# A change to a kernel

A Trainium2 kernel in raw Bass for eight cores. Each change is traced through the code before it is run; then its result is given, and at the end why.

## The inputs

From the reference program:

~~~python
D_MODEL = 2048
BATCH = 1
SEQ = 8192
DEPTH = 1
DEC_BATCH = 4
DEC_SEQ = 2048
HEAD_DIM = 128
N_HEADS_A = 8
N_KV_A = 2
N_HEADS_B = 8
D_A = N_HEADS_A * HEAD_DIM
D_KV_A = N_KV_A * HEAD_DIM
D_B = N_HEADS_B * HEAD_DIM
D_MIX = D_A + D_B
D_IN = D_A + 2 * D_KV_A + D_A + 4 * D_B
N_META = 16
GRID_W = 64
WIN_R_MAX = 8
WIN_C = 16
Q_BLOCK = 128
ROPE_THETA = 10000.0
EPS = 1e-6
def setup_inputs(seed: int = 0) -> dict:
    key = jax.random.key(seed)
    ks = jax.random.split(key, 12)
    f32 = jnp.float32
    return {
        "x_prompt": jax.random.normal(ks[0], (BATCH, SEQ, D_MODEL), f32),
        "x_sample": jax.random.normal(ks[1], (DEC_BATCH, DEC_SEQ, D_MODEL), f32),
        "meta_tokens": jax.random.normal(ks[2], (N_META, D_MODEL), f32),
        "norm_w": 1.0 + 0.02 * jax.random.normal(ks[3], (DEPTH, D_MODEL), f32),
        "w_in": jax.random.normal(ks[4], (DEPTH, D_MODEL, D_IN), f32) * D_MODEL ** -0.5,
        "q_norm_a": 1.0 + 0.02 * jax.random.normal(ks[5], (DEPTH, HEAD_DIM), f32),
        "k_norm_a": 1.0 + 0.02 * jax.random.normal(ks[6], (DEPTH, HEAD_DIM), f32),
        "q_norm_b": 1.0 + 0.02 * jax.random.normal(ks[7], (DEPTH, HEAD_DIM), f32),
        "k_norm_b": 1.0 + 0.02 * jax.random.normal(ks[8], (DEPTH, HEAD_DIM), f32),
        "rpb": 0.1 * jax.random.normal(ks[9], (DEPTH, N_HEADS_B, 2 * WIN_R_MAX - 1, 2 * WIN_C - 1), f32),
        "w_out": jax.random.normal(ks[10], (DEPTH, D_MIX, D_MODEL), f32) * D_MIX ** -0.5,
    }
~~~

## The kernel

This version passes the check below. Parts that the changes do not touch are left out, as marked.

~~~python
import contextlib
import numpy as np
import concourse.bass as bass
import concourse.mybir as mybir
from concourse.bass_utils import run_bass_kernel_spmd
F32 = mybir.dt.float32
BF16 = mybir.dt.bfloat16
ACT = mybir.ActivationFunctionType
ALU = mybir.AluOpType
AX = mybir.AxisListType
D = 2048
HD = 128
NEG = -30000.0
EPS = 1e-6
NCORES = 8
META = 12
G_QA, G_ZA, G_QB, G_KB, G_VB, G_ZB, G_OUT = 0, 6, 10, 14, 18, 22, 26
C_KV = 1024
SEQS = (
    {"tag": "p", "slots": 12, "own": 2, "nk": 64, "cls": (0, 1, 2, 2, 2, 2, 3, 4), "ncls": 5,
     "kts": [list(range(b, b + 5)) for b in range(8)]},
    {"tag": "s", "slots": 10, "own": 0, "nk": 16, "cls": (0, 1, 2, 2, 2, 2, 2, 2), "ncls": 3,
# ... lines 23 to 25 left out
    def __init__(self):
        self.steps, self.cnt, self.n = [], {}, {}
    def num(self, name):
        self.n[name] = self.n.get(name, 0) + 1
        return self.n[name] - 1
    def get(self, name):
        return self.cnt.get(name, 0)
    def add(self, kind, it, **incs):
        s = dict(it)
        s["kind"], s["at"] = kind, dict(self.cnt)
        for name, by in incs.items():
            self.cnt[name] = self.cnt.get(name, 0) + by
        self.steps.append(s)
def pipe(items, stages):
    n = len(items)
    for t in range(n + max(d for d, _ in stages)):
        for d, fn in stages:
            if 0 <= t - d < n:
                fn(items[t - d])
        yield
def vpos(seq, c):
    return (c + 51) % 64 if c < seq["nk"] else 64
def make_plan():
    P = Plan()
    groups = []
    for _ in SEQS:
        for hp in range(4):
# ... lines 53 to 56 left out
    def cast(g):
        P.add("cast", {"g": g}, dcast=16)
        cast_at[g] = P.get("dcast")
    hold = [True]
    def issue():
        if len(loaded) < len(groups):
            i = len(loaded) % (4 if len(loaded) < 4 else 2)
            g = groups[len(loaded)]
            P.add("wl", {"g": g, "slot": i, "cast": cast_at.get(g)}, **{f"dw{i}": 16})
            loaded.append((i, P.get(f"dw{i}")))
    used = [0]
    def next_w(g):
        while not hold[0] and len(loaded) < used[0] + 2 and len(loaded) < len(groups):
            issue()
        assert groups[used[0]] == g
        used[0] += 1
        return loaded[used[0] - 1]
# ... lines 74 to 76 left out
    def load(it):
        if it.get("src"):
            it["x"] = P.num("x")
            P.add("load", {**it, "bias_free": free["pr"][0]}, **{f"dxf{it['x'] % 2}": 16})
    def sq(it):
        if it.get("src"):
            P.add("sq", {**it, "pv_free": r_free[0]["pv"] if "vt" in it else P.get("pv")}, xst=3)
    def sc(it):
        if it.get("src"):
            P.add("sc", it, xb=1)
    def tr(it):
        if it.get("src"):
            it["pair"] = P.num("pair") % 2
            P.add("tr", it, xtr=1)
            it["xtr"] = P.get("xtr")
    def trev_a(it):
        if it.get("src"):
            P.add("trev", {**it, "chunks": (0, 8)})
            it["chunks"] = (8, 16)
    def trev(it):
        if it.get("src"):
            P.add("trev", {**it, "pfree": it.get("pfree", P.get("proj"))}, **{f"pr{it['pair']}": 1})
            xT[it["slot"]] = (f"pr{it['pair']}", P.get(f"pr{it['pair']}"))
    def pj(it):
        if it.get("first"):
            it["grp"]["w"] = next_w(it["grp"]["g"])
        it["pu"] = P.num("u") % 2
        P.add("pj", {**it, "w": it["grp"]["w"], "xT": xT.get(it.get("slot"))}, proj=1)
        it["proj"] = P.get("proj")
    def ev(it):
        pu = it["pu"]
        if it["what"] == "qk":
            it["k"] = P.num("k")
        if it["what"] == "z":
            P.add("zev", it, **{f"ev{pu}": 1})
        else:
            P.add("ev", it, **{f"ev{pu}": 1})
        it["ev"] = (f"ev{pu}", P.get(f"ev{pu}"))
    def rope(it):
        if it.get("rope"):
            it["r"] = P.num("rope") % 4
            it["bex_free"] = r_free[0]["bex"]
            P.add("rope", it, **{f"drope{it['r']}": 16})
            it["rope_at"] = P.get(f"drope{it['r']}")
    def kst(it):
        if it["what"] == "qk":
            P.add("kst", it, qst=4, qp={0: 1, 1: 4}.get(it["g"], 0))
            it["qst"], it["qp"] = P.get("qst"), P.get("qp")
    def qtok(it):
        if it["what"] == "qk":
            P.add("qtok", it, qr=1 if it["g"] == 0 else 0, qt=1)
    def qtr(it):
        if it["what"] == "qk":
            P.add("qtr", it, ttr=1)
            it["ttr"] = P.get("ttr")
    def qcp(it):
        if it["what"] == "qk":
            P.add("qcp", it, tcp=1)
    def kv(it):
        it["pu"] = P.num("u") % 2
        it["k"] = P.num("k")
        it["r_free"] = dict(r_free[0] if it["t"] < 13 else P.cnt)
        for name in ("sc", "pv", "xtr", "asc"):
            it["r_free"][name] = it["r_free"].get(name, 0)
        P.add("kv", {**it, "xT": xT[it["slot"]]}, proj=1)
        it["proj"] = P.get("proj")
    def vev(it):
        P.add("vev", it, vev=1)
        it["vev"] = P.get("vev")
    def kev(it):
        P.add("kev", it, **{f"ev{it['pu']}": 1})
        it["ev"] = (f"ev{it['pu']}", P.get(f"ev{it['pu']}"))
    marks = {"out": 0, "aproj": 0}
    r_free = [{}]
    free = {"sc": [0, 0], "pv": [0, 0], "xtr": [0, 0], "pr": [(0, 0), (0, 0)]}
    def bproj(seq, hp, by_tile=False):
        P.add("ones_b", {"hp": hp, "pv_at": P.get("pv")})
        own, n = seq["own"], seq["slots"]
        items = []
        for name, g, slots in (("KBT", G_KB, list(range(n)) + [META]), ("VBE", G_VB, list(range(n)) + [META]),
                               ("QTB", G_QB, range(own, own + 8)), ("ZGB", G_ZB, range(own, own + 8))):
            grp = {"g": g + hp}
            for i, slot in enumerate(slots):
                items.append({"dst": name, "slot": slot, "grp": grp, "first": i == 0, "hp": hp, "j": i if name[0] in "QZ" else slot,
                              "what": {"K": "qk", "Q": "qk", "V": "v", "Z": "z"}[name[0]], "g": {"K": 3, "Q": 2}.get(name[0], 0) if name[0] in "KQ" else None,
                              "sc_free": free["sc"][hp % 2], "pv_free": free["pv"][hp % 2], "xtr_free": free["xtr"][hp % 2]})
        if by_tile:
            n = seq["slots"] + 1
            items = [it for pair in zip(items[:n], items[n:2 * n]) for it in pair] + items[2 * n:]
            yield from pipe(items, [(6, qtr), (0, pj), (4, qtok), (1, ev), (1, kst), (6, qcp)])
            return
        yield from pipe(items, [(3, qtr), (0, pj), (1, ev), (1, kst), (2, qtok), (3, qcp)])
    def bias(seq, hp):
        P.add("bias", {"hp": hp, "tag": seq["tag"], "ncls": seq["ncls"], "pr": free["pr"][hp % 2], "out": marks["out"]}, **{f"dbias{hp % 2}": 16})
    def battn(seq, hp, gen, inside, after):
# ... lines 172 to 174 left out
        for n, it in enumerate(items):
            it.update(ready)
            it["pv_free"] = pv0 + max(0, n - 2)
        def bs(it):
            it["pair"] = P.num("pair") % 2
            it["i"] = P.num("b")
            P.add("bs", it, sc=1)
            it["sc"] = P.get("sc")
        def badd(it):
            P.add("badd", it, **{f"pr{it['pair']}": 1})
            it["add"] = (f"pr{it['pair']}", P.get(f"pr{it['pair']}"))
        def bexp(it):
            P.add("bexp", it, bex=1)
            it["bex"] = P.get("bex")
        def bpv(it):
            P.add("bpv", it, pv=1)
            it["pv"] = P.get("pv")
        def bfin(it):
            P.add("bfin", it, rl=1, og=1)
# ... lines 194 to 200 left out
            next(gen, None)
        free["sc"][hp % 2], free["pv"][hp % 2] = P.get("sc"), P.get("pv")
        free["pr"][hp % 2] = (P.get("pr0"), P.get("pr1"))
        o = {"src": "ZGB", "hp": hp, "pair": P.num("pair") % 2, "pfree": marks["out"]}
        P.add("tr", {**o, "og": P.get("og")}, xtr=1)
        o["xtr"] = P.get("xtr")
        P.add("trev", o, **{f"pr{o['pair']}": 1})
        free["xtr"][hp % 2] = P.get("xtr")
    def kvphase(seq):
        nk = seq["nk"]
        items = []
        for t in range(nk + 1):
            it = {"t": t, "np": 128 if t < nk else 16, "what": "qk", "g": 1, "dst": "KAT", "tag": seq["tag"], "rope": (seq["tag"], t), "vt": vpos(seq, t)}
            if t == nk and seq["tag"] == "p":
                it.update(src=("p", META), slot=10 + t % 2, plain=True)
            elif t == nk:
                it["slot"] = META
            elif seq["tag"] == "p":
                it.update(src=("xall", t), slot=10 + t % 2, plain=True)
            elif t < 10:
                it["slot"] = t
            else:
                it.update(src=("rest", t - 10), slot=8 + t % 2)
            items.append(it)
        yield from pipe(items, [(0, load), (3, tr), (5, vev), (3, trev), (5, kev), (2, rope), (5, kst), (2, sc), (1, sq), (6, qtok),
                                (7, qtr), (7, qcp), (4, kv)])
    def aproj(seq):
        P.add("qrope", {"tag": seq["tag"]}, gq=1)
        items = []
        for what, g in (("qk", G_QA), ("z", G_ZA)):
            for hp in range(4):
                grp = {"g": g + hp}
                for j in range(8):
                    items.append({"dst": "QTA" if what == "qk" else "ZGA", "slot": seq["own"] + j, "j": j, "grp": grp, "first": j == 0, "hp": hp,
                                  "what": what, "g": 0, "tag": seq["tag"], "rope": False})
        yield from pipe(items, [(4, qtr), (0, pj), (1, ev), (3, qtok), (1, kst), (4, qcp)])
    def aattn(seq):
# ... lines 238 to 244 left out
        def score(it):
            it["i"] = P.num("a")
            it["tri"] = P.num("tri") % 2
            P.add("as", it, asc=1)
            it["asc"] = P.get("asc")
            P.add("aexp", it, **{f"tx{it['tri']}": 1})
            it["exp"] = (f"tx{it['tri']}", P.get(f"tx{it['tri']}"))
        def apv(it):
            P.add("apv", it, pv=1)
            if it["end"]:
                P.add("aoev", {**it, "pv": P.get("pv"), "e": P.num("oe") % 2}, oev=1, rl=1, og=1)
        todo = [g for g in groups[26:34] + groups[34:50] + groups[50:58] if g not in cast_at] if seq["tag"] == "p" else []
        for n, _ in enumerate(pipe(units, [(0, score), (2, apv)])):
            if todo and n % 11 == 1:
                cast(todo.pop(0))
        for h2 in range(4):
            o = {"src": "OGA", "h2": h2, "pair": P.num("pair") % 2}
            P.add("tr", {**o, "og": P.get("og")}, xtr=1)
            o["xtr"] = P.get("xtr")
            P.add("trev", {**o, "pv_at": P.get("pv")}, **{f"pr{o['pair']}": 1})
    def outproj(seq):
        ot = (P.get("pr0"), P.get("pr1"))
        items = []
        for n in range(8):
            grp = {"g": G_OUT + n}
            for j in range(8):
                items.append({"what": "out", "grp": grp, "first": j == 0, "j": j, "n": n, "tag": seq["tag"], "own": seq["own"], "ot": ot})
        def xres(it):
            it["y"] = P.num("y") % 4
            P.add("xres", it, **{f"dxr{it['y']}": 16})
            it["xres"] = P.get(f"dxr{it['y']}")
        def yst(it):
            P.add("yst", it, **{f"dout{it['y']}": 16})
        yield from pipe(items, [(4, ev), (4, yst), (0, xres), (3, pj)])
    def norms(seq, ticks=1):
        slots = list(range(seq["slots"])) + ([META] if seq["tag"] == "p" else [])
        items = [{"src": (seq["tag"], s), "slot": s, "pfree": marks["aproj"]} for s in slots]
        if ticks == 1:
            yield from pipe(items, [(0, load), (3, tr), (3, trev), (2, sc), (1, sq)])
        else:
            spread = [it if n == 0 else {} for it in items for n in range(ticks)]
            yield from pipe(spread, [(8, tr), (8, trev_a), (9, trev), (6, sc), (4, sq), (0, load)])
# ... lines 287 to 307 left out
        for hp in range(3):
# ... lines 309 to 336 left out
def build_program():
    P = make_plan()
    nc = bass.Bass("TRN2", target_bir_lowering=False)
    es = contextlib.ExitStack()
    def dram(name, shape, kind="ExternalInput", dt=F32):
        return nc.dram_tensor(name, list(shape), dt, kind=kind).ap()
# ... lines 343 to 350 left out
    wbf = nc.dram_tensor("wbf", [G_OUT + 8, 128, 16 * 256], BF16).ap()
# ... lines 352 to 356 left out
    with es:
        base = (nc.sbuf_base + 63) // 64 * 64
        cursor = [base]
        def place(name, shape, dt, offset=None):
            size = int(np.prod(shape[1:])) * (4 if dt == F32 else 2)
            if offset is None:
                offset = cursor[0]
                cursor[0] += (size + 31) // 32 * 32
            return nc.alloc_sbuf_tensor_at(name, list(shape), dt, offset=offset)
        def area(size):
            cursor[0] += (size + 31) // 32 * 32
            return cursor[0] - (size + 31) // 32 * 32
        identb = place("identb", [128, 128], BF16)
# ... lines 370 to 374 left out
        st = [place(f"st{i}", [128, 4], F32) for i in range(2)]
# ... lines 376 to 382 left out
        QR = {"p": place("QRp", [128, 8, 2, 128], F32, o_xt), "s": place("QRs", [128, 8, 2, 128], F32, o_xt + 10 * 4096)}
        OTB = place("OTB", [128, 8, 1024], BF16)
        o_og = area(16384)
        OGA = place("OGA", [128, 8, 1024], BF16, o_og)
        wkv = place("wkv", [128, 16, 512], BF16, o_og)
        ws += [place(f"ws{i}", [128, 16, 256], BF16, o_og + 8192 * (i - 2)) for i in (2, 3)]
        o_x = area(25600)
        xf = [place(f"xf{i}", [128, D], F32, o_x + 8192 * i) for i in range(2)]
        xb = [place(f"xb{i}", [128, D], BF16, o_x + 16384 + 4096 * i) for i in range(2)]
        QTA = place("QTA", [128, 8, 1024], BF16, o_x)
        PT = [place(f"PT{i}", [128, 1536], BF16, o_x + 16384 + 3072 * i) for i in range(3)]
        PTB = [place(f"PTB{i}", [128, 768], BF16, o_x + 16384 + 1536 * i) for i in range(3)]
        o_r = area(66656)
        KAT = place("KAT", [128, 2, 8208], BF16, o_r)
        VAE = place("VAE", [128, 65, 2, 130], BF16, o_r + 32832)
        KBT = [place(f"KBT{i}", [128, 2, 13 * 128], BF16, o_r + 21760 * i) for i in range(2)]
        VBE = [place(f"VBE{i}", [128, 13, 2, 130], BF16, o_r + 21760 * i + 6656) for i in range(2)]
        QTB = [place(f"QTB{i}", [128, 2, 1024], BF16, o_r + 21760 * i + 13440) for i in range(2)]
        ZGB = [place(f"ZGB{i}", [128, 8, 256], BF16, o_r + 21760 * i + 17536) for i in range(2)]
        BIAS = [place("BIAS0", [128, 5, 2, 768], BF16, o_x), place("BIAS1", [128, 5, 2, 768], BF16, o_r + 43520)]
        OTA = place("OTA", [128, 8, 1024], BF16, o_r + 43520)
        rpbt = place("rpbt", [128, 3720], F32, o_r + 43520)
        o_g = area(13312)
        gsqt = place("gsqt", [128, 512], F32, o_g)
# ... lines 407 to 411 left out
        SB = [place(f"SB{i}", [128, 768], F32, o_g + 3072 * i) for i in range(2)]
        SB3 = [place(f"SB3_{i}", [128, 768], F32, o_r + 3584 + 3072 * i) for i in range(2)]
        PTB3 = [place(f"PTB3_{i}", [128, 768], BF16, o_r + 9728 + 1536 * i) for i in range(3)]
        OE = [place(f"OE{i}", [128, 2, 2, 129], F32, o_g + 2112 * i) for i in range(2)]
# ... lines 416 to 418 left out
        psA = es.enter_context(nc.psum_tensor("psA", [128, 6, 512], F32))
        psB = es.enter_context(nc.psum_tensor("psB", [128, 2, 512], F32))
        names = ["dcast", "dcr", "sh", "wsc", "dqr", "gq", "dc", "dcp", "ini", "iniA", "dwk", "xst", "xb", "xtr", "pr0", "pr1", "tx0", "tx1", "proj", "ev0", "ev1", "vev", "qst", "qp", "qr",
                 "qt", "ttr", "tcp", "sc", "bex", "pv", "rl", "og", "asc", "oev"]
        names += [f"{n}{i}" for n in ("dxf", "dbias") for i in range(2)] + [f"{n}{i}" for n in ("drope", "dxr", "dout", "dw") for i in range(4)]
        sem = {n: es.enter_context(nc.semaphore(n)) for n in names}
        class Engine:
            def __init__(self, e):
                self.e, self.passed = e, {}
            def wait_ge(self, name, value):
                if value > self.passed.get(name, 0):
                    self.passed[name] = value
                    self.e.wait_ge(sem[name], value)
        def proj_bank(pu):
            return psA[:, 5, :] if pu == 0 else psB[:, 0, :]
        def pair_bf(p):
            return psA[:, 2 * p:2 * p + 2, :].bitcast(BF16).rearrange("p a n -> p (a n)")
        def pair_f(p):
            return psA[:, 2 * p:2 * p + 2, :].rearrange("p a n -> p (a n)")
        psT = psB[:, 1, :].bitcast(BF16)
        psOB = psA[:, 4, 0:129]
        def pso(j):
            return psB[:, j // 2, (j % 2) * 256:(j % 2) * 256 + 129]
        def heads(t):
            return t.rearrange("p (h d) -> p h d", h=2)
        def rows(s):
            name, t = s["src"]
            src = {"xall": xall, "rest": xrest, "p": xloc["p"], "s": xloc["s"]}[name]
            return src[t * 128:(t + 1) * 128, :]
        def qk_dst(s):
            if s["dst"] == "KAT":
                return KAT[:, :, s["t"] * 128:s["t"] * 128 + s["np"]]
            j = s["j"]
            if s["dst"] == "QTA":
                return QTA[:, 2 * s["hp"]:2 * s["hp"] + 2, j * 128:(j + 1) * 128]
            return (KBT if s["dst"] == "KBT" else QTB)[s["hp"] % 2][:, :, j * 128:(j + 1) * 128]
        def sync_program():
            sp, SP = Engine(nc.sync), nc.sync
            SP.dma_start(out=normw[:], in_=normw_t[:, :]).then_inc(sem["dc"], 16)
            SP.dma_start(out=gt[:].rearrange("p g d -> p (g d)"), in_=gains[0:1, :].partition_broadcast(128)).then_inc(sem["dc"], 16)
            for s in P.steps:
                at = lambda n: s["at"].get(n, 0)
                kind = s["kind"]
                if kind == "load":
                    i = s["x"] % 2
                    sp.wait_ge("xb", s["x"] - 1)
                    sp.wait_ge("asc", at("asc"))
                    sp.wait_ge("pr0", s["bias_free"][0])
                    sp.wait_ge("pr1", s["bias_free"][1])
                    SP.dma_start(out=xf[i][:], in_=rows(s)).then_inc(sem[f"dxf{i}"], 16)
                elif kind == "rpb":
                    SP.dma_start(out=rpbt[:], in_=rpbf[0:1, :].partition_broadcast(128)).then_inc(sem["dcr"], 16)
                elif kind == "qrld":
                    sp.wait_ge("proj", s["row_free"])
                    SP.dma_start(out=QR[s["tag"]][:], in_=ropes[s["tag"] + "q"][0:8, :, :, :].rearrange("j p a d -> p j a d")).then_inc(sem["dqr"], 16)
                elif kind == "rope":
                    r = s["r"]
                    sp.wait_ge("qp", at("qp"))
                    sp.wait_ge("qr", at("qr"))
                    sp.wait_ge("bex", s["bex_free"])
                    src = ropes[s["rope"][0]][s["rope"][1], :, :, :]
                    SP.dma_start(out=rope_t[r][:], in_=src).then_inc(sem[f"drope{r}"], 16)
# ... lines 481 to 490 left out
        def pool_program():
            po, POOL = Engine(nc.gpsimd), nc.gpsimd
            POOL.dma_start(out=identb[:], in_=identd[:, :]).then_inc(sem["dcp"], 16)
            for s in P.steps:
                at = lambda n: s["at"].get(n, 0)
                kind = s["kind"]
                if kind == "wl":
                    po.wait_ge("proj", at("proj"))
                    src = w_grp
                    if s["cast"]:
                        po.wait_ge("dcast", s["cast"])
                        src = wbf
                    POOL.dma_start(out=ws[s["slot"]][:].rearrange("p c n -> p (c n)"), in_=src[s["g"], :, :]).then_inc(sem[f"dw{s['slot']}"], 16)
                elif kind == "cast":
                    po.wait_ge("asc", at("asc"))
                    POOL.dma_start(out=wbf[s["g"], :, :], in_=w_grp[s["g"], :, :]).then_inc(sem["dcast"], 16)
                elif kind == "wkv":
                    po.wait_ge("xtr", at("xtr"))
                    po.wait_ge("proj", at("proj"))
                    POOL.dma_start(out=wkv[:].rearrange("p c n -> p (c n)"), in_=w_kv[:, :]).then_inc(sem["dwk"], 16)
                elif kind == "bias":
                    hp = s["hp"]
                    po.wait_ge("pr0", s["pr"][0])
                    po.wait_ge("pr1", s["pr"][1])
                    po.wait_ge("xb", at("xb"))
                    po.wait_ge("proj", s["out"])
                    po.wait_ge("sh", 4 if hp == 1 else 0)
                    dst = BIAS[hp % 2][:].rearrange("p c h n -> p (c h n)")[:, 0:s["ncls"] * 1536]
                    POOL.dma_start(out=dst, in_=biases[s["tag"]][hp, :, :, :].rearrange("p c n -> p (c n)")).then_inc(sem[f"dbias{hp % 2}"], 16)
                elif kind == "kst" and s["g"] == 0:
                    k, b = s["k"] % 3, s["k"] % 2
# ... lines 522 to 554 left out
        def act_program():
# ... lines 556 to 558 left out
            ac.wait_ge("iniA", 1)
            ACTE.activation(out=negc[:], in_=negc[:], func=ACT.Exp, scale=0.5).then_inc(sem["iniA"], 1)
            for s in P.steps:
                at = lambda n: s["at"].get(n, 0)
                kind = s["kind"]
                if kind == "sq":
                    x, i = s["x"], s["x"] % 2
                    ac.wait_ge(f"dxf{i}", 16 * (x // 2 + 1))
                    ac.wait_ge("xtr", at("xtr"))
                    ac.wait_ge("pv", s["pv_free"])
                    ACTE.activation(out=xb[i][:], in_=xf[i][:], func=ACT.Square, accum_out=st[i][:, 0:1]).then_inc(sem["xst"], 1)
                    ac.wait_ge("xst", 3 * x + 1)
                    ACTE.activation(out=st[i][:, 1:2], in_=st[i][:, 0:1], func=ACT.Ln, scale=1.0 / D, bias=epst[:]).then_inc(sem["xst"], 1)
                    ac.wait_ge("xst", 3 * x + 2)
                    ACTE.activation(out=st[i][:, 2:3], in_=st[i][:, 1:2], func=ACT.Exp, scale=-0.5).then_inc(sem["xst"], 1)
                elif kind == "kev":
                    k = s["k"]
                    ac.wait_ge("vev", s["vev"])
                    ac.wait_ge("qt", k - 2)
                    ACTE.copy(out=wk[k % 3][:], in_=proj_bank(s["pu"])[:, 0:256]).then_inc(sem[f"ev{s['pu']}"], 1)
                elif kind == "kst":
                    k, q0 = s["k"] % 3, at("qst")
# ... lines 581 to 583 left out
                    for h in range(2):
                        hs = slice(h * 128, (h + 1) * 128)
                        ACTE.activation(out=junk[:, hs], in_=wk[k][:, hs], func=ACT.Square, accum_out=w[:, h:h + 1]).then_inc(sem["qst"], 1)
                    ac.wait_ge("qst", q0 + 2)
                    ACTE.activation(out=w[:, 2:4], in_=w[:, 0:2], func=ACT.Ln, scale=1.0 / HD, bias=epst[:]).then_inc(sem["qst"], 1)
                    ac.wait_ge("qst", q0 + 3)
                    ACTE.activation(out=w[:, 4:6], in_=w[:, 2:4], func=ACT.Exp, scale=-0.5).then_inc(sem["qst"], 1)
                elif kind == "zev":
                    ac.wait_ge("proj", s["proj"])
                    if s["dst"] == "ZGB":
                        ac.wait_ge("xtr", s["xtr_free"])
                        dst = ZGB[s["hp"] % 2][:, s["j"], :]
                    else:
                        ac.wait_ge("xtr", at("xtr"))
                        dst = OGA[:, s["j"], s["hp"] * 256:(s["hp"] + 1) * 256]
                    ACTE.activation(out=dst, in_=proj_bank(s["pu"])[:, 0:256], func=ACT.Silu).then_inc(sem[f"ev{s['pu']}"], 1)
                elif kind == "bexp":
                    n = 128 * len(s["kts"])
                    ac.wait_ge(*s["add"])
                    ac.wait_ge("sh", 4)
                    ac.wait_ge("pv", s["pv_free"])
                    ac.wait_ge("xtr", at("xtr"))
                    ACTE.activation(out=(PTB3 if s["hp"] == 3 else PTB)[s["i"] % 3][:, 0:n], in_=(SB3 if s["hp"] == 3 else SB)[s["i"] % 2][:, 0:n], func=ACT.Exp, bias=negc[:, 1:2]).then_inc(sem["bex"], 1)
                elif kind == "aexp":
                    p = s["i"] % 3
# ... lines 609 to 622 left out
        def dve_program():
# ... lines 624 to 634 left out
            sc = float(HD) ** -0.5
            DVE.tensor_scalar(out=gt[:, 0, :], in0=gt[:, 0, :], scalar1=sc, scalar2=None, op0=ALU.mult).then_inc(ini, 1)
            DVE.tensor_scalar(out=gt[:, 2, :], in0=gt[:, 2, :], scalar1=sc, scalar2=None, op0=ALU.mult).then_inc(ini, 1)
            dv.wait_ge("ini", N_INI)
            for s in P.steps:
                at = lambda n: s["at"].get(n, 0)
                kind = s["kind"]
                if kind == "sc":
                    i = s["x"] % 2
                    dv.wait_ge("xst", 3 * s["x"] + 3)
                    DVE.tensor_scalar(out=xb[i][:], in0=xf[i][:], scalar1=st[i][:, 2:3], scalar2=None, op0=ALU.mult).then_inc(sem["xb"], 1)
                elif kind == "shift":
                    sh = sem["sh"]
                    dv.wait_ge("dcr", 16)
                    DVE.tensor_reduce(out=gmx[:, 4:5], in_=rpbt[:], axis=AX.X, op=ALU.max).then_inc(sh, 1)
                    dv.wait_ge("sh", 1)
                    DVE.tensor_scalar(out=gmx[:, 5:6], in0=gmx[:, 4:5], scalar1=0.0, scalar2=None, op0=ALU.max).then_inc(sh, 1)
                    dv.wait_ge("iniA", 2)
                    dv.wait_ge("sh", 2)
# ... lines 654 to 661 left out
                elif kind == "qrope":
# ... lines 663 to 668 left out
                    for h2 in range(2):
                        ins = DVE.tensor_tensor(out=sv[:, :, :, h2, :], in0=sv[:, :, :, h2, :],
                                                in1=gv[:, :, 1 - h2, :].unsqueeze(1).broadcast_to([128, 8, 2, 32]), op=ALU.mult)
                    ins.then_inc(gq, 1)
                elif kind == "trev":
                    dv.wait_ge("xtr", s["xtr"])
                    pr = sem[f"pr{s['pair']}"]
                    if s["src"] == "ZGB":
                        dv.wait_ge("proj", s["pfree"])
                        DVE.tensor_copy(out=OTB[:, 2 * s["hp"]:2 * s["hp"] + 2, :].rearrange("p h t -> p (h t)"), in_=pair_bf(s["pair"])).then_inc(pr, 1)
                    elif s["src"] == "OGA":
                        dv.wait_ge("pv", s["pv_at"])
                        DVE.tensor_copy(out=OTA[:, 2 * s["h2"]:2 * s["h2"] + 2, :].rearrange("p h t -> p (h t)"), in_=pair_bf(s["pair"])).then_inc(pr, 1)
                    elif s.get("plain"):
                        dv.wait_ge("proj", s["pfree"])
                        DVE.tensor_copy(out=xnT[:, s["slot"], :, :].rearrange("p c t -> p (c t)"), in_=pair_bf(s["pair"])).then_inc(pr, 1)
                    else:
                        c0, c1 = s.get("chunks", (0, 16))
                        dv.wait_ge("proj", s.get("pfree", 0))
                        ins = DVE.tensor_tensor(out=xnT[:, s["slot"], c0:c1, :], in0=pair_bf(s["pair"]).rearrange("p (c t) -> p c t", c=16)[:, c0:c1, :],
                                                in1=normw[:, c0:c1].unsqueeze(2).broadcast_to([128, c1 - c0, 128]), op=ALU.mult)
                        if c1 == 16:
                            ins.then_inc(pr, 1)
                elif kind == "ones_b":
                    if s["hp"] < 2:
# ... lines 694 to 697 left out
                    done = sem[f"ev{s['pu']}"]
# ... lines 699 to 704 left out
                        DVE.tensor_copy(out=VBE[s["hp"] % 2][:, s["slot"], :, 0:128], in_=heads(src)).then_inc(done, 1)
# ... lines 706 to 748 left out
                elif kind == "badd":
                    n, i = 128 * len(s["kts"]), s["i"]
                    dv.wait_ge("sc", s["sc"])
                    dv.wait_ge(f"dbias{s['hp'] % 2}", s["dbias"])
                    dv.wait_ge("bex", i - 1)
                    for y in range(4):
                        dv.wait_ge(f"dout{y}", at(f"dout{y}"))
                    DVE.tensor_tensor(out=(SB3 if s["hp"] == 3 else SB)[i % 2][:, 0:n], in0=pair_f(s["pair"])[:, 0:n], in1=BIAS[s["hp"] % 2][:, s["cls"], s["hl"], 0:n],
                                      op=ALU.add).then_inc(sem[f"pr{s['pair']}"], 1)
                elif kind == "bfin":
                    z = ZGB[s["hp"] % 2][:, s["b"], s["hl"] * 128:(s["hl"] + 1) * 128]
                    dv.wait_ge("pv", s["pv"])
                    dv.wait_ge("ev0", s["z"][0])
                    dv.wait_ge("ev1", s["z"][1])
                    dv.wait_ge("og", at("og"))
                    DVE.reciprocal(out=rl[:, 0:1], in_=psOB[:, 128:129]).then_inc(sem["rl"], 1)
                    dv.wait_ge("rl", at("rl") + 1)
                    DVE.scalar_tensor_tensor(out=z, in0=psOB[:, 0:128], scalar=rl[:, 0:1], in1=z, op0=ALU.mult, op1=ALU.mult).then_inc(sem["og"], 1)
                elif kind == "aoev":
                    o = OE[s["e"]]
# ... lines 769 to 773 left out
                    dv.wait_ge("oev", at("oev") + 1)
                    dv.wait_ge("og", at("og"))
                    DVE.reciprocal(out=rl[:].rearrange("p (a b c) -> p a b c", a=2, b=2), in_=o[:, :, :, 128:129]).then_inc(sem["rl"], 1)
                    dv.wait_ge("rl", at("rl") + 1)
                    for j in range(4):
                        z = OGA[:, s["qc"] * 4 + j, s["h"] * 128:(s["h"] + 1) * 128]
                        ins = DVE.scalar_tensor_tensor(out=z, in0=o[:, j // 2, j % 2, 0:128], scalar=rl[:, j:j + 1], in1=z, op0=ALU.mult, op1=ALU.mult)
                    ins.then_inc(sem["og"], 1)
        def pe_program():
            pe, PE = Engine(nc.tensor), nc.tensor
            pe.wait_ge("dcp", 16)
            for s in P.steps:
                at = lambda n: s["at"].get(n, 0)
                kind = s["kind"]
                if kind == "tr":
                    p = s["pair"]
                    pe.wait_ge(f"pr{p}", at(f"pr{p}"))
                    pe.wait_ge("tx0", at("tx0"))
                    pe.wait_ge("tx1", at("tx1"))
                    if s["src"] in ("ZGB", "OGA"):
                        pe.wait_ge("og", s["og"])
                    else:
                        pe.wait_ge("xb", s["x"] + 1)
                    for c in range(16):
                        if s["src"] == "ZGB":
                            blk = ZGB[s["hp"] % 2][:, c % 8, (c // 8) * 128:(c // 8) * 128 + 128]
                        elif s["src"] == "OGA":
                            h = 2 * s["h2"] + c // 8
                            blk = OGA[:, c % 8, h * 128:(h + 1) * 128]
                        else:
                            blk = xb[s["x"] % 2][:, c * 128:(c + 1) * 128]
                        ins = PE.transpose(out=pair_bf(p)[:, c * 128:(c + 1) * 128], in_=blk, identity=identb[:])
                    ins.then_inc(sem["xtr"], 1)
                elif kind in ("pj", "kv"):
                    pu = s["pu"]
                    pe.wait_ge(f"ev{pu}", at(f"ev{pu}"))
                    pe.wait_ge("tx1" if pu == 0 else "oev", at("tx1") if pu == 0 else at("oev"))
                    if kind == "kv":
                        pe.wait_ge("dwk", at("dwk"))
# ... lines 813 to 815 left out
                    else:
                        slot, ready = s["w"]
                        pe.wait_ge(f"dw{slot}", ready)
                        w, n = ws[slot], 256
                        if s["what"] == "out":
                            pe.wait_ge("pr0", s["ot"][0])
                            pe.wait_ge("pr1", s["ot"][1])
                        else:
                            pe.wait_ge(*s["xT"])
                    for c in range(16):
# ... lines 826 to 829 left out
                        ins = PE.matmul(proj_bank(pu)[:, 0:n], lhsT=lhs, rhs=w[:, c, :], start=(c == 0), stop=(c == 15))
                    ins.then_inc(sem["proj"], 1)
                elif kind == "qtr":
                    pe.wait_ge("qt", s["k"] + 1)
# ... lines 834 to 847 left out
                    ins.then_inc(sem["sc"], 1)
# ... lines 849 to 858 left out
                    ins.then_inc(sem["pv"], 1)
# ... lines 860 to 884 left out
                    ins.then_inc(sem["pv"], 1)
# ... lines 886 to 891 left out
N_INI = 7
def _rope_tables(rows, cols):
    half = 64
    inv = (10000.0 ** (-np.arange(0, half, 2, dtype=np.float32) / half)).astype(np.float32)
    ar = rows.astype(np.float32)[:, None] * inv[None, :]
    ac = cols.astype(np.float32)[:, None] * inv[None, :]
    cr, sr, cc, sc = np.cos(ar), np.sin(ar), np.cos(ac), np.sin(ac)
    C = np.concatenate([cr, cr, cc, cc], axis=1)
    S = np.concatenate([-sr, sr, -sc, sc], axis=1)
    return np.stack([C, S], axis=1).astype(np.float32)
def _tile_rope(T):
    p = np.arange(128)
    return _rope_tables(2 * T + p // 64, p % 64)
def _meta_rope():
    r = np.zeros((128,), np.int64) - 1
    c = np.arange(128) % 16
    return _rope_tables(r, c)
def _tables(tag, rows, tiles, copied, rpb):
# ... lines 910 to 913 left out
    for b in range(8):
        if seq["cls"].index(seq["cls"][b]) != b:
            continue
        T = tiles[seq["own"] + b]
        qr, qc = 2 * T + p[None, :] // 64, p[None, :] % 64
# ... lines 919 to 929 left out
_NC_CACHE = {}
def kernel(x_prompt, x_sample, meta_tokens, norm_w, w_in, q_norm_a, k_norm_a, q_norm_b, k_norm_b, rpb, w_out):
# ... lines 932 to 943 left out
    def tile(xs, t):
        return xs[t * 128:(t + 1) * 128]
# ... lines 946 to 962 left out
        order = [15 - t if hi else t for t in range(16)]
# ... lines 964 to 975 left out
    for i in range(NCORES):
# ... lines 977 to 979 left out
        for j in range(8):
            T = 15 - j if hi else j
# ... lines 982 to 984 left out
~~~

## The check

Each version is built for the chip and then run in the instruction-level simulator with its race detector on. The run must end, and the outputs must be finite and agree with the reference within bounds. A version can fail by a data race, a semaphore race, a deadlock, NaN or inf, wrong values, a read of memory that it has not written, or a refusal by the build. The simulator fills memory that was never written with NaN and refuses most reads of bytes that still belong to an earlier tile. The race detector takes semaphore waits and drains, with what follows from them, as order. Queue order serves between TensorE's matmuls and transposes, except in the row-tile case below; on another engine it does not order a compute instruction's write after an earlier compute instruction's read, whatever the distance. It also counts as data races, when nothing orders them, two engines on one PSUM bank and 32-partition quadrant, reads included; two matmuls from different row tiles of one tiling mode into one bank and quadrant; and two Pool instructions in which different Q7 cores both read or both write the same 16 partitions, the cores being counted from each operand's start partition. A wait on an engine's compute instruction covers its earlier compute instructions. Most reads of SBUF or PSUM bytes last written under another tensor's name are refused, padding included.

## Change 1, to the kernel above

~~~diff
--- before.py
+++ after.py
@@ -148,7 +148,7 @@
         it["ev"] = (f"ev{it['pu']}", P.get(f"ev{it['pu']}"))
     marks = {"out": 0, "aproj": 0}
     r_free = [{}]
-    free = {"sc": [0, 0], "pv": [0, 0], "xtr": [0, 0], "pr": [(0, 0), (0, 0)]}
+    free = {"sc": [0, 0], "pv": [0, 0], "zt": [0, 0], "pr": [(0, 0), (0, 0)]}
     def bproj(seq, hp, by_tile=False):
         P.add("ones_b", {"hp": hp, "pv_at": P.get("pv")})
         own, n = seq["own"], seq["slots"]
@@ -159,7 +159,7 @@
             for i, slot in enumerate(slots):
                 items.append({"dst": name, "slot": slot, "grp": grp, "first": i == 0, "hp": hp, "j": i if name[0] in "QZ" else slot,
                               "what": {"K": "qk", "Q": "qk", "V": "v", "Z": "z"}[name[0]], "g": {"K": 3, "Q": 2}.get(name[0], 0) if name[0] in "KQ" else None,
-                              "sc_free": free["sc"][hp % 2], "pv_free": free["pv"][hp % 2], "xtr_free": free["xtr"][hp % 2]})
+                              "sc_free": free["sc"][hp % 2], "pv_free": free["pv"][hp % 2], "zt_free": free["zt"][hp % 2]})
         if by_tile:
             n = seq["slots"] + 1
             items = [it for pair in zip(items[:n], items[n:2 * n]) for it in pair] + items[2 * n:]
@@ -201,11 +201,8 @@
             next(gen, None)
         free["sc"][hp % 2], free["pv"][hp % 2] = P.get("sc"), P.get("pv")
         free["pr"][hp % 2] = (P.get("pr0"), P.get("pr1"))
-        o = {"src": "ZGB", "hp": hp, "pair": P.num("pair") % 2, "pfree": marks["out"]}
-        P.add("tr", {**o, "og": P.get("og")}, xtr=1)
-        o["xtr"] = P.get("xtr")
-        P.add("trev", o, **{f"pr{o['pair']}": 1})
-        free["xtr"][hp % 2] = P.get("xtr")
+        P.add("zt", {"hp": hp, "pfree": marks["out"]}, **{f"dzt{hp % 2}": 16})
+        free["zt"][hp % 2] = P.get(f"dzt{hp % 2}")
     def kvphase(seq):
         nk = seq["nk"]
         items = []
@@ -253,17 +250,14 @@
             P.add("apv", it, pv=1)
             if it["end"]:
                 P.add("aoev", {**it, "pv": P.get("pv"), "e": P.num("oe") % 2}, oev=1, rl=1, og=1)
+                i = P.num("ot") % 4
+                P.add("ot", {**it, "og": P.get("og"), "i": i}, **{f"dot{i}": 16})
         todo = [g for g in groups[26:34] + groups[34:50] + groups[50:58] if g not in cast_at] if seq["tag"] == "p" else []
         for n, _ in enumerate(pipe(units, [(0, score), (2, apv)])):
             if todo and n % 11 == 1:
                 cast(todo.pop(0))
-        for h2 in range(4):
-            o = {"src": "OGA", "h2": h2, "pair": P.num("pair") % 2}
-            P.add("tr", {**o, "og": P.get("og")}, xtr=1)
-            o["xtr"] = P.get("xtr")
-            P.add("trev", {**o, "pv_at": P.get("pv")}, **{f"pr{o['pair']}": 1})
     def outproj(seq):
-        ot = (P.get("pr0"), P.get("pr1"))
+        ot = [(name, P.get(name)) for name in ("dot0", "dot1", "dot2", "dot3", "dzt0", "dzt1")]
         items = []
         for n in range(8):
             grp = {"g": G_OUT + n}
@@ -398,9 +392,11 @@
         KBT = [place(f"KBT{i}", [128, 2, 13 * 128], BF16, o_r + 21760 * i) for i in range(2)]
         VBE = [place(f"VBE{i}", [128, 13, 2, 130], BF16, o_r + 21760 * i + 6656) for i in range(2)]
         QTB = [place(f"QTB{i}", [128, 2, 1024], BF16, o_r + 21760 * i + 13440) for i in range(2)]
-        ZGB = [place(f"ZGB{i}", [128, 8, 256], BF16, o_r + 21760 * i + 17536) for i in range(2)]
+        ZGB = [place(f"ZGB{i}", [128, 2, 1024], BF16, o_r + 21760 * i + 17536) for i in range(2)]
         BIAS = [place("BIAS0", [128, 5, 2, 768], BF16, o_x), place("BIAS1", [128, 5, 2, 768], BF16, o_r + 43520)]
-        OTA = place("OTA", [128, 8, 1024], BF16, o_r + 43520)
+        OTA = place("OTA", [128, 8, 1024], BF16, o_x)
+        xfs = [place(f"xfs{i}", [128, D], F32, o_r + 21760 + 8192 * i) for i in range(2)]
+        xbs = [place(f"xbs{i}", [128, D], BF16, o_r + 43520 + 4096 * i) for i in range(2)]
         rpbt = place("rpbt", [128, 3720], F32, o_r + 43520)
         o_g = area(13312)
         gsqt = place("gsqt", [128, 512], F32, o_g)
@@ -420,7 +416,7 @@
         psB = es.enter_context(nc.psum_tensor("psB", [128, 2, 512], F32))
         names = ["dcast", "dcr", "sh", "wsc", "dqr", "gq", "dc", "dcp", "ini", "iniA", "dwk", "xst", "xb", "xtr", "pr0", "pr1", "tx0", "tx1", "proj", "ev0", "ev1", "vev", "qst", "qp", "qr",
                  "qt", "ttr", "tcp", "sc", "bex", "pv", "rl", "og", "asc", "oev"]
-        names += [f"{n}{i}" for n in ("dxf", "dbias") for i in range(2)] + [f"{n}{i}" for n in ("drope", "dxr", "dout", "dw") for i in range(4)]
+        names += [f"{n}{i}" for n in ("dxf", "dbias", "dzt") for i in range(2)] + [f"{n}{i}" for n in ("drope", "dxr", "dout", "dw", "dot") for i in range(4)]
         sem = {n: es.enter_context(nc.semaphore(n)) for n in names}
         class Engine:
             def __init__(self, e):
@@ -445,6 +441,8 @@
             name, t = s["src"]
             src = {"xall": xall, "rest": xrest, "p": xloc["p"], "s": xloc["s"]}[name]
             return src[t * 128:(t + 1) * 128, :]
+        def row_bufs(s):
+            return (xfs, xbs) if s["src"][0] == "s" else (xf, xb)
         def qk_dst(s):
             if s["dst"] == "KAT":
                 return KAT[:, :, s["t"] * 128:s["t"] * 128 + s["np"]]
@@ -465,7 +463,19 @@
                     sp.wait_ge("asc", at("asc"))
                     sp.wait_ge("pr0", s["bias_free"][0])
                     sp.wait_ge("pr1", s["bias_free"][1])
-                    SP.dma_start(out=xf[i][:], in_=rows(s)).then_inc(sem[f"dxf{i}"], 16)
+                    if s["src"][0] == "s":
+                        sp.wait_ge("pv", at("pv"))
+                    SP.dma_start(out=row_bufs(s)[0][i][:], in_=rows(s)).then_inc(sem[f"dxf{i}"], 16)
+                elif kind == "zt":
+                    hp = s["hp"]
+                    sp.wait_ge("og", at("og"))
+                    sp.wait_ge("proj", s["pfree"])
+                    SP.dma_start_transpose(out=OTB[:, 2 * hp:2 * hp + 2, :].rearrange("p h (b t) -> p (h b) t", b=8),
+                                           in_=ZGB[hp % 2][:].rearrange("p h n -> p (h n)")).then_inc(sem[f"dzt{hp % 2}"], 16)
+                elif kind == "ot":
+                    sp.wait_ge("og", s["og"])
+                    SP.dma_start_transpose(out=OTA[:, s["h"], s["qc"] * 512:(s["qc"] + 1) * 512].rearrange("p (j t) -> p j t", j=4),
+                                           in_=OGA[:, s["h"], s["qc"] * 512:(s["qc"] + 1) * 512]).then_inc(sem[f"dot{s['i']}"], 16)
                 elif kind == "rpb":
                     SP.dma_start(out=rpbt[:], in_=rpbf[0:1, :].partition_broadcast(128)).then_inc(sem["dcr"], 16)
                 elif kind == "qrld":
@@ -505,7 +515,8 @@
                     po.wait_ge("asc", at("asc"))
                     POOL.dma_start(out=wbf[s["g"], :, :], in_=w_grp[s["g"], :, :]).then_inc(sem["dcast"], 16)
                 elif kind == "wkv":
-                    po.wait_ge("xtr", at("xtr"))
+                    for i in range(4):
+                        po.wait_ge(f"dot{i}", at(f"dot{i}"))
                     po.wait_ge("proj", at("proj"))
                     POOL.dma_start(out=wkv[:].rearrange("p c n -> p (c n)"), in_=w_kv[:, :]).then_inc(sem["dwk"], 16)
                 elif kind == "bias":
@@ -513,6 +524,7 @@
                     po.wait_ge("pr0", s["pr"][0])
                     po.wait_ge("pr1", s["pr"][1])
                     po.wait_ge("xb", at("xb"))
+                    po.wait_ge("xtr", at("xtr") if hp == 1 else 0)
                     po.wait_ge("proj", s["out"])
                     po.wait_ge("sh", 4 if hp == 1 else 0)
                     dst = BIAS[hp % 2][:].rearrange("p c h n -> p (c h n)")[:, 0:s["ncls"] * 1536]
@@ -566,7 +578,8 @@
                     ac.wait_ge(f"dxf{i}", 16 * (x // 2 + 1))
                     ac.wait_ge("xtr", at("xtr"))
                     ac.wait_ge("pv", s["pv_free"])
-                    ACTE.activation(out=xb[i][:], in_=xf[i][:], func=ACT.Square, accum_out=st[i][:, 0:1]).then_inc(sem["xst"], 1)
+                    f, o = row_bufs(s)
+                    ACTE.activation(out=o[i][:], in_=f[i][:], func=ACT.Square, accum_out=st[i][:, 0:1]).then_inc(sem["xst"], 1)
                     ac.wait_ge("xst", 3 * x + 1)
                     ACTE.activation(out=st[i][:, 1:2], in_=st[i][:, 0:1], func=ACT.Ln, scale=1.0 / D, bias=epst[:]).then_inc(sem["xst"], 1)
                     ac.wait_ge("xst", 3 * x + 2)
@@ -591,12 +604,13 @@
                 elif kind == "zev":
                     ac.wait_ge("proj", s["proj"])
                     if s["dst"] == "ZGB":
-                        ac.wait_ge("xtr", s["xtr_free"])
-                        dst = ZGB[s["hp"] % 2][:, s["j"], :]
+                        ac.wait_ge(f"dzt{s['hp'] % 2}", s["zt_free"])
+                        dst = ZGB[s["hp"] % 2][:, :, s["j"] * 128:(s["j"] + 1) * 128]
                     else:
-                        ac.wait_ge("xtr", at("xtr"))
-                        dst = OGA[:, s["j"], s["hp"] * 256:(s["hp"] + 1) * 256]
-                    ACTE.activation(out=dst, in_=proj_bank(s["pu"])[:, 0:256], func=ACT.Silu).then_inc(sem[f"ev{s['pu']}"], 1)
+                        for i in range(4):
+                            ac.wait_ge(f"dot{i}", at(f"dot{i}"))
+                        dst = OGA[:, 2 * s["hp"]:2 * s["hp"] + 2, s["j"] * 128:(s["j"] + 1) * 128]
+                    ACTE.activation(out=dst, in_=heads(proj_bank(s["pu"])[:, 0:256]), func=ACT.Silu).then_inc(sem[f"ev{s['pu']}"], 1)
                 elif kind == "bexp":
                     n = 128 * len(s["kts"])
                     ac.wait_ge(*s["add"])
@@ -642,7 +656,8 @@
                 if kind == "sc":
                     i = s["x"] % 2
                     dv.wait_ge("xst", 3 * s["x"] + 3)
-                    DVE.tensor_scalar(out=xb[i][:], in0=xf[i][:], scalar1=st[i][:, 2:3], scalar2=None, op0=ALU.mult).then_inc(sem["xb"], 1)
+                    f, o = row_bufs(s)
+                    DVE.tensor_scalar(out=o[i][:], in0=f[i][:], scalar1=st[i][:, 2:3], scalar2=None, op0=ALU.mult).then_inc(sem["xb"], 1)
                 elif kind == "shift":
                     sh = sem["sh"]
                     dv.wait_ge("dcr", 16)
@@ -673,13 +688,7 @@
                 elif kind == "trev":
                     dv.wait_ge("xtr", s["xtr"])
                     pr = sem[f"pr{s['pair']}"]
-                    if s["src"] == "ZGB":
-                        dv.wait_ge("proj", s["pfree"])
-                        DVE.tensor_copy(out=OTB[:, 2 * s["hp"]:2 * s["hp"] + 2, :].rearrange("p h t -> p (h t)"), in_=pair_bf(s["pair"])).then_inc(pr, 1)
-                    elif s["src"] == "OGA":
-                        dv.wait_ge("pv", s["pv_at"])
-                        DVE.tensor_copy(out=OTA[:, 2 * s["h2"]:2 * s["h2"] + 2, :].rearrange("p h t -> p (h t)"), in_=pair_bf(s["pair"])).then_inc(pr, 1)
-                    elif s.get("plain"):
+                    if s.get("plain"):
                         dv.wait_ge("proj", s["pfree"])
                         DVE.tensor_copy(out=xnT[:, s["slot"], :, :].rearrange("p c t -> p (c t)"), in_=pair_bf(s["pair"])).then_inc(pr, 1)
                     else:
@@ -756,7 +765,7 @@
                     DVE.tensor_tensor(out=(SB3 if s["hp"] == 3 else SB)[i % 2][:, 0:n], in0=pair_f(s["pair"])[:, 0:n], in1=BIAS[s["hp"] % 2][:, s["cls"], s["hl"], 0:n],
                                       op=ALU.add).then_inc(sem[f"pr{s['pair']}"], 1)
                 elif kind == "bfin":
-                    z = ZGB[s["hp"] % 2][:, s["b"], s["hl"] * 128:(s["hl"] + 1) * 128]
+                    z = ZGB[s["hp"] % 2][:, s["hl"], s["b"] * 128:(s["b"] + 1) * 128]
                     dv.wait_ge("pv", s["pv"])
                     dv.wait_ge("ev0", s["z"][0])
                     dv.wait_ge("ev1", s["z"][1])
@@ -776,7 +785,7 @@
                     DVE.reciprocal(out=rl[:].rearrange("p (a b c) -> p a b c", a=2, b=2), in_=o[:, :, :, 128:129]).then_inc(sem["rl"], 1)
                     dv.wait_ge("rl", at("rl") + 1)
                     for j in range(4):
-                        z = OGA[:, s["qc"] * 4 + j, s["h"] * 128:(s["h"] + 1) * 128]
+                        z = OGA[:, s["h"], (s["qc"] * 4 + j) * 128:(s["qc"] * 4 + j + 1) * 128]
                         ins = DVE.scalar_tensor_tensor(out=z, in0=o[:, j // 2, j % 2, 0:128], scalar=rl[:, j:j + 1], in1=z, op0=ALU.mult, op1=ALU.mult)
                     ins.then_inc(sem["og"], 1)
         def pe_program():
@@ -790,19 +799,9 @@
                     pe.wait_ge(f"pr{p}", at(f"pr{p}"))
                     pe.wait_ge("tx0", at("tx0"))
                     pe.wait_ge("tx1", at("tx1"))
-                    if s["src"] in ("ZGB", "OGA"):
-                        pe.wait_ge("og", s["og"])
-                    else:
-                        pe.wait_ge("xb", s["x"] + 1)
+                    pe.wait_ge("xb", s["x"] + 1)
                     for c in range(16):
-                        if s["src"] == "ZGB":
-                            blk = ZGB[s["hp"] % 2][:, c % 8, (c // 8) * 128:(c // 8) * 128 + 128]
-                        elif s["src"] == "OGA":
-                            h = 2 * s["h2"] + c // 8
-                            blk = OGA[:, c % 8, h * 128:(h + 1) * 128]
-                        else:
-                            blk = xb[s["x"] % 2][:, c * 128:(c + 1) * 128]
-                        ins = PE.transpose(out=pair_bf(p)[:, c * 128:(c + 1) * 128], in_=blk, identity=identb[:])
+                        ins = PE.transpose(out=pair_bf(p)[:, c * 128:(c + 1) * 128], in_=row_bufs(s)[1][s["x"] % 2][:, c * 128:(c + 1) * 128], identity=identb[:])
                     ins.then_inc(sem["xtr"], 1)
                 elif kind in ("pj", "kv"):
                     pu = s["pu"]
@@ -818,8 +817,8 @@
                         pe.wait_ge(f"dw{slot}", ready)
                         w, n = ws[slot], 256
                         if s["what"] == "out":
-                            pe.wait_ge("pr0", s["ot"][0])
-                            pe.wait_ge("pr1", s["ot"][1])
+                            for name, value in s["ot"]:
+                                pe.wait_ge(name, value)
                         else:
                             pe.wait_ge(*s["xT"])
                     for c in range(16):
~~~

### Trace

1. The diff, hunk by hunk.
 - `free`: the `"xtr"` entry becomes `"zt"`; `bproj` items carry `zt_free`.
 - `battn` tail: the PE `tr` and DVE `trev` of ZGB become a step `zt` that adds 16 to `dzt{hp % 2}`.
 - `aattn`: each `aoev` is followed by `ot`, adding 16 to `dot{i}`; the four OGA `tr`/`trev` pairs go.
 - `outproj`: `ot` becomes six (semaphore, value) pairs.
 - Placement: ZGB becomes `[128, 2, 1024]`, OTA moves from `o_r + 43520` to `o_x`, and new `xfs` (`o_r + 21760`) and `xbs` (`o_r + 43520`) appear.
 - Semaphores `dzt0..1` and `dot0..3`; `row_bufs`.
 - SP: loads of "s" rows also wait on `pv`; `zt` and `ot` are `dma_start_transpose`.
 - Pool: `wkv` waits on `dot`; `bias` for hp 1 waits on `xtr`.
 - ACT: `sq` uses `row_bufs`; `zev` waits on `dzt`/`dot` and writes head-major.
 - DVE: `sc`, `trev`, `bfin` and `aoev` follow the new layouts. PE: `tr` handles x rows only; the output projection waits on the six pairs.

2. Layout. `zev` writes `ZGB[:, :, j*128:(j+1)*128]` from `heads(...)`, 2 x 128 on both sides. `bfin` reads and writes `ZGB[:, hl, b*128:...]`. `zt` sends input `[128, 2048]` to output `[128, 16, 128]`, block h*8+b, which is OTB head 2hp+h, tokens b*128 onward. `ot` sends `[128, 512]` to `[128, 4, 128]`. The old PE code used c//8 for the head and c%8 for the tile, so the content agrees.

3. Is the DMA transpose legal here? The data is bf16, the issuer is SP (HWDGE), the destination is SBUF, there are 128 partitions, and the offsets are multiples of 32 bytes relative to 64-aligned areas. The Trainium skill's DMA page warns that transposes from two streams corrupt each other; all the printed ones are on SP, one stream. Whether the builder takes the rearranged 3-D output is not shown in the printed lines; the shapes give no reason against it.

4. OTA over QTA, both 16384 bytes at `o_x`. For h=0, qc=0, `ot` writes OTA[:, 0, 0:512], the bytes of QTA[:, 0, 0:512]. `sp.wait_ge("og", s["og"])` follows that unit's `aoev`, which follows its last `pv`, which is behind its scores on PE. Reading `aoev`'s four j per (h, qc) as one unit, later scores read other slices. The unit list itself is left out. No clash appears for unit 0, a middle one such as h=4, qc=0, or the last, h=7, qc=1.

5. Could `dot` be a semaphore race? Sixteen `ot` steps per sequence put four DMAs on each of `dot0..3`, with no completion wait between them. The printed consumers wait for totals at step time: 64 after p, 128 after s. A total needs every increment in full, so mixed arrivals cannot satisfy it early. For `dzt0`, hp 2's `zev` waits 16 before refilling ZGB0, and `bfin` and `og` carry that to the second `zt`; there the DMAs do not overlap.

6. New row buffers. `xfs` spans `o_r+21760..38144`, over KAT and VAE. Its load waits on `asc` and on `pv` at the step, closing the earlier attention reads. `xbs` spans `o_r+43520..51712`; `sq` waits on `pv_free` and `xtr`. BIAS1 over it is closed by the new `xtr` wait, if the left-out schedule puts that bias after the norms. KBT1 writes follow projections whose `xT` waits cover the transposes, and through `xb` and `xst` the reads of `xfs`.

7. Deadlock? `zt` waits on `og` and `marks["out"]`, `ot` on an `og` value just produced. Both name earlier steps only, so SP being in order forms no printed cycle.

8. Now the waits that went with the removed PE transposes. The `tr` of ZGB waited on `og` and added to `xtr`, so any `xtr` wait taken after it meant "ZGB has been read". The users were: `zev` through `xtr_free`, replaced; `wkv`, replaced; `zev` on OGA, replaced; and the kv phase, through
 `for name in ("sc", "pv", "xtr", "asc"): it["r_free"][name] = it["r_free"].get(name, 0)`.
 That line is unchanged. What did its `xtr` protect?

9. Byte sums. KAT is `[128, 2, 8208]` bf16 at `o_r`: head 1 begins at 16416, tile t at 16416 + 256t. ZGB0 is `o_r+17536..21632`. Tile 4, head 1 is 17440..17696, so it overlaps; tile 12 is 19488..19744, inside; tile 20 is 21536..21792, the last overlap. VAE starts at 32832 with 520 bytes per vt; ZGB1 is 39296..43392, so vt 12 (39072..39592) to vt 20 overlap. `vpos` gives vt 12 at c=25 for the prompt.

10. Who orders KAT tile 4 after hp 2's `zt` read of ZGB0? Printed waits on `dzt` exist in two places: `zev` for ZGB, next reached on parity 0 by s, hp 0; and `outproj`, after attention. Both come after the prompt's kv phase. `r_free[0]` for t < 13 and `P.cnt` from 13 on are snapshots. Would a left-out consumer loop over every name in the snapshot, and so pick up `dzt0`? The line fills in zeros for four names, which indexing by those names needs and a loop over items would not. The left-out lines are unchanged, so none can name `dzt`.

11. Is there an indirect order? SP issues `zt` and then the `xall` row loads; kv tile 4 needs its own load to finish, on `dxf1`. The skill's DMA page says completion is not FIFO per issuing engine, so a later load's full count says nothing about `zt`. `og` orders the start of `zt` only. `pr`, `ev` and `xtr` come from engines that never waited on `dzt0` for this transfer. The remaining `xtr` wait now covers x-row transposes only. The KAT writer in `qcp` is left out, but the conflict does not depend on its engine.

12. The same gap for ZGB1: hp 3's `zt` reads `o_r+39296..43392`, and the VAE write at c=25 waits on nothing in `dzt1`. Order is still missing there.

13. Other removed waits. The ZGB `tr` on PE waited on `og`, protecting psOB in bank 4 from later scores. In `aproj`, `pj` waits on `ev` increments from DVE instructions after the last `bfin`, which covers it. `pj` out waits on `dot`, thus on `og` and `oev`, covering psB.

14. Weighing. The strongest fault is the ZGB0 read by the `zt` DMA against KAT head 1 tiles 4 to 20, where the replaced `xtr` wait has no `dzt` counterpart. It is met in the prompt's kv phase, before any output. The ZGB1/VAE gap comes later. Builder refusal of the transpose pattern is a smaller possibility, as is a left-out generic wait. The forecast is a data race.

Verdict before the run: it fails with a data race (chance of passing: 15 in 100).

### Result

The version passed the check. It also gave the right result on a Trainium2 chip.

## Why change 1 passed

A near version failed with a data race:

~~~text
RaceCondition: Single-core race (core 0)
WRITE(wkv_66) without proper synchronization with prior op READ(OGA_65) that updates dot0 to 16, but this WRITE only waited on dot0 >= 0. Both are SDMA packets (numbered per (queue, engine) ring, over the whole run, in the order their producers registered them): prior is packets on HWDGE queue of SP (qSPDynamicHW) engines 0,1,2,3,4,5,6,7,8,9,10,11,12,13,14,15 (#151 on engine 0); current is packets on SWDGE queue 0 (qPoolDynamic) engines 0,1,2,3,4,5,6,7,8,9,10,11,12,13,14,15 (#63 on engine 0): different DMA queues, and nothing but a waited semaphore orders packets across queues. Remedy: wait th [cut]
[cut]
~~~

From that version to this one:

~~~diff
--- before.py
+++ after.py
@@ -516,5 +516,6 @@
                     POOL.dma_start(out=wbf[s["g"], :, :], in_=w_grp[s["g"], :, :]).then_inc(sem["dcast"], 16)
                 elif kind == "wkv":
-                    po.wait_ge("xtr", at("xtr"))
+                    for i in range(4):
+                        po.wait_ge(f"dot{i}", at(f"dot{i}"))
                     po.wait_ge("proj", at("proj"))
                     POOL.dma_start(out=wkv[:].rearrange("p c n -> p (c n)"), in_=w_kv[:, :]).then_inc(sem["dwk"], 16)
~~~

The riskiest hand-over is the one the near version lacked. `wkv` is placed at `o_og`, on the bytes of `OGA`. Before the change PE read `OGA`, so `po.wait_ge("xtr", at("xtr"))` covered those reads. Now SP's `ot` DMA reads it, and `xtr` no longer counts that read. The near version kept the old wait and failed with WRITE(wkv_66) against READ(OGA_65), which updates `dot0` to 16, while the write had waited for "dot0 >= 0". Its `proj` wait did not close the pair. This version waits on `dot0` to `dot3` at their step totals, so every increment of the earlier `ot` transfers has arrived.

The message gives the rule: the two are on different DMA queues, the HWDGE queue of SP and SWDGE queue 0, and only a waited semaphore orders packets across queues.

The `ZGB0` read by `zt` against the `KAT` write needs no `dzt` wait. Later SP transfers use the same queue, and the DMA page says that when a later descriptor completes on an SDMA engine, earlier ones have finished reading. For the prompt, `sq` waits for the full `dxf` count of an `xall` load, and the chain `sc`, `tr`, `trev`, `kv` leads to the `KAT` write. That the detector credits this is likely, not stated by the message, and the lines that place the `xall` loads after `zt` in the plan are left out.

The trace in hindsight. Step 11 went wrong: "a later load's full count says nothing about `zt`". It used the page's line that completion is not FIFO per issuing engine and passed over the neighbouring rule, that within one queue of one SDMA engine a later descriptor's completion proves earlier reads finished. `zt` is only a reader of `ZGB`. By that page's rule for k, a load into 128 partitions of `xf` runs on all 16 engines, so its full count covers every engine `zt` can use. The printed `ac.wait_ge(f"dxf{i}", 16 * (x // 2 + 1))` then starts the chain to the `KAT` write.

The conclusions of steps 12 and 14 fall with it. What step 10 says of the printed `dzt` waits holds, but a missing `dzt` wait is not a missing order. Tile c=25 in step 12 also has its own `xall` load. The byte sums of step 9 recount correctly. For the sample sequence, tiles below 10 have no row load in the kv phase; SP's `rope` transfers are the likely carrier there, their consumer's wait being left out. Step 8 rightly marked `wkv` as replaced. Step 3's "64-aligned areas" is not shown: only `base` is rounded to 64, and `place` and `area` round sizes to 32, which is still the alignment that the transpose needs.

To carry over. When a PE read becomes a DMA read, find every reuse of the source bytes: a writer on another DMA queue needs a semaphore wait that follows from that read's end, most simply on that DMA's own semaphore. A writer that follows the full count of a later DMA on the same queue and the same SDMA engines is already behind the read.
